# Split-weight slot rotation in the MLP Winograd GEMM, and the buffers and chunk index of the down-projection operand sums

A Trainium2 kernel in Tile, reviewed for correctness before it was run.

## The reference

~~~python
import jax, jax.numpy as jnp
from jax import lax
import numpy as np
import math
D_MODEL = 2048
BATCH = 1
SEQ = 256
DEPTH = 1
N_META = 16
HEAD_DIM = 64
RWKV_HEADS = 16
RWKV_WIDTH = RWKV_HEADS * HEAD_DIM
FOX_HEADS = 16
FOX_WIDTH = FOX_HEADS * HEAD_DIM
DECAY_LORA = 96
AAA_LORA = 96
GATE_LORA = 256
D_FF = -(-8 * D_MODEL // (3 * 256)) * 256
Q_BLOCK = 128
RMS_EPS = 1e-6
GN_EPS = 64e-5
ATTN_SCALE = HEAD_DIM ** -0.5
RWKV_SPLITS = (RWKV_WIDTH, 2 * RWKV_WIDTH, 3 * RWKV_WIDTH,
               3 * RWKV_WIDTH + DECAY_LORA, 3 * RWKV_WIDTH + DECAY_LORA + AAA_LORA)
RWKV_COLS = 3 * RWKV_WIDTH + DECAY_LORA + AAA_LORA + GATE_LORA
FOX_SPLITS = (FOX_WIDTH, 2 * FOX_WIDTH, 3 * FOX_WIDTH)
FOX_COLS = 3 * FOX_WIDTH + FOX_HEADS
N_IN = RWKV_COLS + FOX_COLS + 2 * D_MODEL
F32 = jnp.float32
def _rms(x, g):
    xf = x.astype(F32)
    xf = xf * lax.rsqrt(jnp.mean(xf * xf, axis=-1, keepdims=True) + RMS_EPS)
    return xf.astype(x.dtype) * g
def _wkv7_scan(r, w, k, v, a, b):
    B, L, H, N = r.shape
    def step(S, inp):
        r_t, w_t, k_t, v_t, a_t, b_t = inp
        sa = jnp.einsum('bhvk,bhk->bhv', S, a_t)
        S = (S * w_t[:, :, None, :] + sa[..., None] * b_t[:, :, None, :]
             + v_t[..., None] * k_t[:, :, None, :])
        return S, jnp.einsum('bhvk,bhk->bhv', S, r_t)
    xs = tuple(jnp.swapaxes(t, 0, 1) for t in (r, w, k, v, a, b))
    _, y = lax.scan(step, jnp.zeros((B, H, N, N), F32), xs)
    return jnp.swapaxes(y, 0, 1)
def _rwkv7(z, w0, w2, a0, a2, g2, k_k, k_a, r_k, gn_w, gn_b):
    B, L, _ = z.shape
    r, k, v, wd, ad, gd = jnp.split(z, RWKV_SPLITS, axis=-1)
    w_log = -jax.nn.softplus(-(w0 + jnp.tanh(wd) @ w2).astype(F32)) - 0.5
    decay = jnp.exp(-jnp.exp(w_log))
    a = jax.nn.sigmoid((a0 + ad @ a2).astype(F32))
    g = jax.nn.sigmoid(gd) @ g2
    heads = lambda t: t.reshape(B, L, RWKV_HEADS, HEAD_DIM)
    kk = heads((k * k_k).astype(F32))
    kk = kk / jnp.maximum(jnp.sqrt(jnp.sum(kk * kk, axis=-1, keepdims=True)), 1e-12)
    kf = k.astype(F32) * (1.0 + (a - 1.0) * k_a.astype(F32))
    rh, kh, vh, ah, dh = heads(r.astype(F32)), heads(kf), heads(v.astype(F32)), heads(a), heads(decay)
    y = _wkv7_scan(rh, dh, kh, vh, -kk, kk * ah)
    mu = jnp.mean(y, axis=-1, keepdims=True)
    var = jnp.mean(jnp.square(y - mu), axis=-1, keepdims=True)
    y = (y - mu) * lax.rsqrt(var + GN_EPS)
    y = y * gn_w.astype(F32).reshape(RWKV_HEADS, HEAD_DIM) + gn_b.astype(F32).reshape(RWKV_HEADS, HEAD_DIM)
    y = y + jnp.sum(rh * kh * r_k.astype(F32), axis=-1, keepdims=True) * vh
    return y.reshape(B, L, RWKV_WIDTH).astype(z.dtype) * g
def _fox(z, q_g, k_g, f_bias):
    B, L, _ = z.shape
    q, k, v, fl = jnp.split(z, FOX_SPLITS, axis=-1)
    q = _rms(q.reshape(B, L, FOX_HEADS, HEAD_DIM), q_g)
    k = _rms(k.reshape(B, L, FOX_HEADS, HEAD_DIM), k_g)
    v = v.reshape(B, L, FOX_HEADS, HEAD_DIM)
    log_f = jax.nn.log_sigmoid(fl.astype(F32) + f_bias.astype(F32))
    c = jnp.swapaxes(jnp.cumsum(log_f, axis=1), 1, 2)
    bounds = [(0, N_META)] + [(s, min(s + Q_BLOCK, L)) for s in range(N_META, L, Q_BLOCK)]
    outs = []
    for s, e in bounds:
        sc = jnp.einsum('bqhd,bkhd->bhqk', q[:, s:e], k[:, :e]).astype(F32) * ATTN_SCALE
        sc = sc + c[:, :, s:e, None] - c[:, :, None, :e]
        causal = jnp.arange(s, e)[:, None] >= jnp.arange(e)[None, :]
        p = jax.nn.softmax(jnp.where(causal, sc, -jnp.inf), axis=-1)
        outs.append(jnp.einsum('bhqk,bkhd->bqhd', p.astype(v.dtype), v[:, :e]))
    return jnp.concatenate(outs, axis=1).reshape(B, L, FOX_WIDTH)
def _layer(h, n1, w_in, mu, w0, w2, a0, a2, g2, k_k, k_a, r_k, gn_w, gn_b,
           q_g, k_g, f_bias, w_a, w_b, w_o, n2, w_gu, w_dn):
    xn = _rms(h, n1)
    proj = xn @ w_in
    z_rwkv, z_fox, z_gate = jnp.split(proj, (RWKV_COLS, RWKV_COLS + FOX_COLS), axis=-1)
    z_prev = jnp.pad(z_rwkv, ((0, 0), (1, 0), (0, 0)))[:, :-1]
    z_rwkv = z_rwkv + (z_prev - z_rwkv) * mu
    y_a = _rwkv7(z_rwkv, w0, w2, a0, a2, g2, k_k, k_a, r_k, gn_w, gn_b)
    y_b = _fox(z_fox, q_g, k_g, f_bias)
    gates = jax.nn.sigmoid(z_gate.astype(F32)).astype(h.dtype)
    g_a, g_b = jnp.split(gates, 2, axis=-1)
    merged = g_a * (y_a @ w_a) + g_b * (y_b @ w_b)
    h = h + merged @ w_o
    gate, up = jnp.split(_rms(h, n2) @ w_gu, 2, axis=-1)
    return h + (jax.nn.silu(gate) * up) @ w_dn
def first_inputs(seed: int = 0) -> dict:
    key = jax.random.key(seed)
    ks = jax.random.split(key, 24)
    nrm = lambda k, shape, scale: jax.random.normal(k, shape, F32) * scale
    Dp = DEPTH
    return {
        'x': nrm(ks[0], (BATCH, SEQ, D_MODEL), 1.0),
        'meta_tokens': nrm(ks[1], (N_META, D_MODEL), 1.0),
        'norm1_g': 1.0 + nrm(ks[2], (Dp, D_MODEL), 0.05),
        'w_in': nrm(ks[3], (Dp, D_MODEL, N_IN), D_MODEL ** -0.5),
        'rwkv_mu': jax.random.uniform(ks[4], (Dp, RWKV_COLS), F32, 0.0, 1.0),
        'rwkv_w0': jax.random.uniform(ks[5], (Dp, RWKV_WIDTH), F32, -5.0, -1.0),
        'rwkv_w2': nrm(ks[6], (Dp, DECAY_LORA, RWKV_WIDTH), 0.5 * DECAY_LORA ** -0.5),
        'rwkv_a0': nrm(ks[7], (Dp, RWKV_WIDTH), 0.1),
        'rwkv_a2': nrm(ks[8], (Dp, AAA_LORA, RWKV_WIDTH), 0.5 * AAA_LORA ** -0.5),
        'rwkv_g2': nrm(ks[9], (Dp, GATE_LORA, RWKV_WIDTH), GATE_LORA ** -0.5),
        'rwkv_k_k': 0.85 + nrm(ks[10], (Dp, RWKV_WIDTH), 0.05),
        'rwkv_k_a': 1.0 + nrm(ks[11], (Dp, RWKV_WIDTH), 0.05),
        'rwkv_r_k': nrm(ks[12], (Dp, RWKV_HEADS, HEAD_DIM), 0.1),
        'rwkv_gn_w': 1.0 + nrm(ks[13], (Dp, RWKV_WIDTH), 0.05),
        'rwkv_gn_b': nrm(ks[14], (Dp, RWKV_WIDTH), 0.01),
        'fox_q_norm_g': 1.0 + nrm(ks[15], (Dp, HEAD_DIM), 0.05),
        'fox_k_norm_g': 1.0 + nrm(ks[16], (Dp, HEAD_DIM), 0.05),
        'fox_f_bias': jax.random.uniform(ks[17], (Dp, FOX_HEADS), F32, 1.0, 4.0),
        'w_branch_a': nrm(ks[18], (Dp, RWKV_WIDTH, D_MODEL), RWKV_WIDTH ** -0.5),
        'w_branch_b': nrm(ks[19], (Dp, FOX_WIDTH, D_MODEL), FOX_WIDTH ** -0.5),
        'w_o': nrm(ks[20], (Dp, D_MODEL, D_MODEL), D_MODEL ** -0.5),
        'norm2_g': 1.0 + nrm(ks[21], (Dp, D_MODEL), 0.05),
        'w_gate_up': nrm(ks[22], (Dp, D_MODEL, 2 * D_FF), D_MODEL ** -0.5),
        'w_down': nrm(ks[23], (Dp, D_FF, D_MODEL), D_FF ** -0.5),
    }
def first_block(x, meta_tokens, norm1_g, w_in, rwkv_mu, rwkv_w0, rwkv_w2, rwkv_a0, rwkv_a2,
              rwkv_g2, rwkv_k_k, rwkv_k_a, rwkv_r_k, rwkv_gn_w, rwkv_gn_b, fox_q_norm_g,
              fox_k_norm_g, fox_f_bias, w_branch_a, w_branch_b, w_o, norm2_g, w_gate_up, w_down):
    B = x.shape[0]
    meta = jnp.broadcast_to(meta_tokens.astype(x.dtype)[None], (B, N_META, D_MODEL))
    h = jnp.concatenate([meta, x], axis=1)
    for l in range(DEPTH):
        h = _layer(h, norm1_g[l], w_in[l], rwkv_mu[l], rwkv_w0[l], rwkv_w2[l], rwkv_a0[l],
                   rwkv_a2[l], rwkv_g2[l], rwkv_k_k[l], rwkv_k_a[l], rwkv_r_k[l], rwkv_gn_w[l],
                   rwkv_gn_b[l], fox_q_norm_g[l], fox_k_norm_g[l], fox_f_bias[l], w_branch_a[l],
                   w_branch_b[l], w_o[l], norm2_g[l], w_gate_up[l], w_down[l])
    return h[:, N_META:]
CHUNK = 64
EPS = 1e-6
SB_HEADS = 8
SB_HEAD_DIM = 128
SB_WIDTH = SB_HEADS * SB_HEAD_DIM
MLA_HEADS = 8
MLA_NOPE_DIM = 128
MLA_ROPE_DIM = 64
MLA_QK_DIM = MLA_NOPE_DIM + MLA_ROPE_DIM
MLA_V_DIM = 128
MLA_WIDTH = MLA_HEADS * MLA_V_DIM
Q_LORA_RANK = 512
KV_LORA_RANK = 256
ROPE_THETA = 10000.0
D_MIX = SB_WIDTH + MLA_WIDTH
IN_SPLITS = (SB_WIDTH, SB_WIDTH, SB_WIDTH, SB_WIDTH,
             Q_LORA_RANK, KV_LORA_RANK, MLA_ROPE_DIM, MLA_WIDTH)
D_IN = sum(IN_SPLITS)
def rms_norm(x, w):
    xf = x.astype(jnp.float32)
    y = xf * lax.rsqrt(jnp.mean(xf * xf, axis=-1, keepdims=True) + EPS)
    return (y * w.astype(jnp.float32)).astype(x.dtype)
def rope_tables(positions):
    inv_freq = ROPE_THETA ** (-jnp.arange(0, MLA_ROPE_DIM, 2, dtype=jnp.float32) / MLA_ROPE_DIM)
    ang = positions.astype(jnp.float32)[..., None] * inv_freq
    return jnp.cos(ang), jnp.sin(ang)
def apply_rope(x, cos, sin):
    x1, x2 = jnp.split(x.astype(jnp.float32), 2, axis=-1)
    out = jnp.concatenate([x1 * cos - x2 * sin, x2 * cos + x1 * sin], axis=-1)
    return out.astype(x.dtype)
def to_heads(t, n_heads):
    b, s, _ = t.shape
    return t.reshape(b, s, n_heads, -1).transpose(0, 2, 1, 3)
def from_heads(t):
    b, h, s, d = t.shape
    return t.transpose(0, 2, 1, 3).reshape(b, s, h * d)
def stick_breaking_attention(q, k, v):
    seq, d = q.shape[2], q.shape[3]
    scale = 1.0 / math.sqrt(d)
    outs = []
    for b0 in range(0, seq, Q_BLOCK):
        kl = b0 + Q_BLOCK
        z = jnp.einsum('bhqd,bhkd->bhqk', q[:, :, b0:kl], k[:, :, :kl]).astype(jnp.float32) * scale
        t_idx = b0 + jnp.arange(Q_BLOCK)[:, None]
        s_idx = jnp.arange(kl)[None, :]
        before = s_idx < t_idx
        log_keep = jnp.where(before, jax.nn.log_sigmoid(-z), 0.0)
        later = lax.cumsum(log_keep, axis=3, reverse=True) - log_keep
        a = jnp.where(before, jnp.exp(jax.nn.log_sigmoid(z) + later), 0.0)
        outs.append(jnp.einsum('bhqk,bhkd->bhqd', a.astype(v.dtype), v[:, :, :kl]))
    return jnp.concatenate(outs, axis=2)
def chunk_causal_softmax_attention(q, k, v):
    seq, d = q.shape[2], q.shape[3]
    scale = 1.0 / math.sqrt(d)
    outs = []
    for b0 in range(0, seq, Q_BLOCK):
        kl = b0 + Q_BLOCK
        s_ = jnp.einsum('bhqd,bhkd->bhqk', q[:, :, b0:kl], k[:, :, :kl]).astype(jnp.float32) * scale
        t_chunk = (b0 + jnp.arange(Q_BLOCK))[:, None] // CHUNK
        s_chunk = jnp.arange(kl)[None, :] // CHUNK
        s_ = jnp.where(s_chunk <= t_chunk, s_, -jnp.inf)
        p = jax.nn.softmax(s_, axis=-1)
        outs.append(jnp.einsum('bhqk,bhkd->bhqd', p.astype(v.dtype), v[:, :, :kl]))
    return jnp.concatenate(outs, axis=2)
def hybrid_layer(x, cos, sin, pre_norm_w, w_in, q_norm_w, w_q_up, kv_norm_w, w_kv_up, w_out, post_norm_w):
    b, s, _ = x.shape
    h = rms_norm(x, pre_norm_w)
    proj = h @ w_in
    split_pts = tuple(int(i) for i in np.cumsum(IN_SPLITS)[:-1])
    sb_q, sb_k, sb_v, sb_gate, c_q, c_kv, k_rope, mla_gate = jnp.split(proj, split_pts, axis=-1)
    o_a = from_heads(stick_breaking_attention(to_heads(sb_q, SB_HEADS),
                                              to_heads(sb_k, SB_HEADS),
                                              to_heads(sb_v, SB_HEADS)))
    q_full = (rms_norm(c_q, q_norm_w) @ w_q_up).reshape(b, s, MLA_HEADS, MLA_QK_DIM)
    q_nope, q_rot = jnp.split(q_full, [MLA_NOPE_DIM], axis=-1)
    q_rot = apply_rope(q_rot, cos[:, :, None, :], sin[:, :, None, :])
    kv = (rms_norm(c_kv, kv_norm_w) @ w_kv_up).reshape(b, s, MLA_HEADS, MLA_NOPE_DIM + MLA_V_DIM)
    k_nope, v_mla = jnp.split(kv, [MLA_NOPE_DIM], axis=-1)
    k_rot = apply_rope(k_rope, cos, sin)
    k_rot = jnp.broadcast_to(k_rot[:, :, None, :], (b, s, MLA_HEADS, MLA_ROPE_DIM))
    q_mla = jnp.concatenate([q_nope, q_rot], axis=-1).transpose(0, 2, 1, 3)
    k_mla = jnp.concatenate([k_nope, k_rot], axis=-1).transpose(0, 2, 1, 3)
    o_b = from_heads(chunk_causal_softmax_attention(q_mla, k_mla, v_mla.transpose(0, 2, 1, 3)))
    mixed = jnp.concatenate([o_a * jax.nn.silu(sb_gate), o_b * jax.nn.silu(mla_gate)], axis=-1)
    y = mixed @ w_out
    return x + rms_norm(y, post_norm_w)
def second_inputs(seed: int = 0) -> dict:
    key = jax.random.key(seed)
    ks = jax.random.split(key, 12)
    f32 = jnp.float32
    x = jax.random.normal(ks[0], (BATCH, SEQ, D_MODEL), f32)
    positions = jnp.broadcast_to(jnp.arange(SEQ, dtype=jnp.int32)[None, :], (BATCH, SEQ))
    pre_norm_w = 1.0 + 0.05 * jax.random.normal(ks[1], (DEPTH, D_MODEL), f32)
    w_in = jax.random.normal(ks[2], (DEPTH, D_MODEL, D_IN), f32) * D_MODEL ** -0.5
    q_norm_w = 1.0 + 0.05 * jax.random.normal(ks[3], (DEPTH, Q_LORA_RANK), f32)
    w_q_up = jax.random.normal(ks[4], (DEPTH, Q_LORA_RANK, MLA_HEADS * MLA_QK_DIM), f32) * Q_LORA_RANK ** -0.5
    kv_norm_w = 1.0 + 0.05 * jax.random.normal(ks[5], (DEPTH, KV_LORA_RANK), f32)
    w_kv_up = jax.random.normal(ks[6], (DEPTH, KV_LORA_RANK, MLA_HEADS * (MLA_NOPE_DIM + MLA_V_DIM)), f32) * KV_LORA_RANK ** -0.5
    w_out = jax.random.normal(ks[7], (DEPTH, D_MIX, D_MODEL), f32) * D_MIX ** -0.5
    post_norm_w = 1.0 + 0.05 * jax.random.normal(ks[8], (DEPTH, D_MODEL), f32)
    return {'x': x, 'positions': positions, 'pre_norm_w': pre_norm_w, 'w_in': w_in,
            'q_norm_w': q_norm_w, 'w_q_up': w_q_up, 'kv_norm_w': kv_norm_w, 'w_kv_up': w_kv_up,
            'w_out': w_out, 'post_norm_w': post_norm_w}
def second_block(x, positions, pre_norm_w, w_in, q_norm_w, w_q_up, kv_norm_w, w_kv_up, w_out, post_norm_w):
    cos, sin = rope_tables(positions)
    for i in range(DEPTH):
        x = hybrid_layer(x, cos, sin, pre_norm_w[i], w_in[i], q_norm_w[i], w_q_up[i],
                         kv_norm_w[i], w_kv_up[i], w_out[i], post_norm_w[i])
    return x
def setup_inputs(seed=0):
    out = dict(first_inputs(seed))
    for name, value in second_inputs(seed + 1).items():
        if name != "x":
            out[name + "_2"] = value
    return out
def reference(
    x, meta_tokens, norm1_g, w_in, rwkv_mu, rwkv_w0, rwkv_w2, rwkv_a0, rwkv_a2, rwkv_g2,
    rwkv_k_k, rwkv_k_a, rwkv_r_k, rwkv_gn_w, rwkv_gn_b, fox_q_norm_g, fox_k_norm_g, fox_f_bias,
    w_branch_a, w_branch_b, w_o, norm2_g, w_gate_up, w_down, positions_2, pre_norm_w_2, w_in_2,
    q_norm_w_2, w_q_up_2, kv_norm_w_2, w_kv_up_2, w_out_2, post_norm_w_2,
):
    x = first_block(
        x, meta_tokens, norm1_g, w_in, rwkv_mu, rwkv_w0, rwkv_w2, rwkv_a0, rwkv_a2, rwkv_g2,
        rwkv_k_k, rwkv_k_a, rwkv_r_k, rwkv_gn_w, rwkv_gn_b, fox_q_norm_g, fox_k_norm_g,
        fox_f_bias, w_branch_a, w_branch_b, w_o, norm2_g, w_gate_up, w_down,
    )
    return second_block(
        x, positions_2, pre_norm_w_2, w_in_2, q_norm_w_2, w_q_up_2, kv_norm_w_2, w_kv_up_2,
        w_out_2, post_norm_w_2,
    )
_drawn_inputs = setup_inputs
def setup_inputs(seed=0):
    import zlib
    import numpy as np
    out = dict(_drawn_inputs(seed))
    spreads = {}
    factors = {'rwkv_w2': 5.021,
     'rwkv_a0': 3.316,
     'rwkv_k_k': 4.471,
     'rwkv_k_a': 2.691,
     'rwkv_gn_w': 2.726,
     'rwkv_gn_b': 8.0,
     'fox_q_norm_g': 6.286,
     'fox_k_norm_g': 4.678,
     'q_norm_w_2': 7.92,
     'kv_norm_w_2': 5.388}
    for name, (base, spread) in spreads.items():
        noise = np.random.default_rng([zlib.crc32(name.encode()), seed]).standard_normal(out[name].shape)
        drawn = base * np.exp(spread * noise) if base else spread * noise
        out[name] = __import__('jax').numpy.asarray(drawn.astype(out[name].dtype))
    for name, factor in factors.items():
        out[name] = (out[name] * factor).astype(out[name].dtype)
    return out
~~~

## The kernel before

This version passed the check below.

Parts that the change does not touch are left out, as marked.

~~~python
from contextlib import ExitStack
import numpy as np
import concourse.bass as bass
import concourse.tile as tile
from concourse import mybir
F32 = mybir.dt.float32
F32R = mybir.dt.float32r
I32 = mybir.dt.int32
AF = mybir.ActivationFunctionType
ALU = mybir.AluOpType
AX = mybir.AxisListType
D = 2048
SEQ = 256
META = 16
L = SEQ + META
LP = 288
DFF = 5632
HD = 64
KAPPA = float(np.exp(-0.5))
AHEAD = 300
GATES = ((), (4,), (5,), (6, 7, 0, 1, 2, 3))
BANKS = {"g": 4, "q": 2, "f": 2}
NEG = -1.0e30
BIG = 3.0e38
_VEC = {}
# ... lines 26 to 34 left out
NVEC = _vec_layout()
MAGIC = 12582912.0
# ... lines 37 to 45 left out
TWO_PI = _two_pi_parts()
def _constants():
# ... lines 48 to 55 left out
    c["mmask"] = np.tile(pm < np.arange(32)[None, :], (1, 2)).astype(f)
# ... lines 57 to 85 left out
def prep(i):
    a = {}
    A = np.ascontiguousarray
# ... lines 89 to 102 left out
    parts = {
# ... lines 104 to 106 left out
        "qg": np.tile(np.asarray(i["fox_q_norm_g"])[0], 2)[:, None],
        "kg": np.tile(np.asarray(i["fox_k_norm_g"])[0], 2)[:, None],
# ... lines 109 to 124 left out
    def wA(w, kpc):
        K, N = w.shape
        kt = K // 128
        return A(w.reshape(kt // kpc, kpc, 128, N // 128, 128).transpose(3, 0, 2, 1, 4))
    def wB(w, n=512):
        K, N = w.shape
# ... lines 131 to 147 left out
    a["w_gu"] = wB(np.asarray(i["w_gate_up"])[0])
    a["w_dn"] = wB(np.asarray(i["w_down"])[0])
    w = np.asarray(i["w_in_2"])[0]
    a["w2_qk"] = wA(w[:, :2048], 8)
# ... lines 152 to 166 left out
def body(tc, a, out):
    nc = tc.nc
    V, S, P, G = nc.vector, nc.scalar, nc.tensor, nc.gpsimd
    QD = nc.sync
    PSUM = bass.MemoryType.PSUM
    with ExitStack() as top:
        pool = lambda name, bufs=1, **k: top.enter_context(tc.tile_pool(name=name, bufs=bufs, **k))
# ... lines 174 to 177 left out
        dp = top.enter_context(tc.tile_pool(name="dp", bufs=1, space=bass.MemoryType.DRAM))
        def T(p, shape, tag, dt=F32, bufs=None):
            k = {} if bufs is None else {"bufs": bufs}
            return p.tile(list(shape), dt, tag=tag, name=tag, **k)
        def bank(tag="q"):
            return pg.tile([128, 512], F32, tag=tag, name=tag, bufs=BANKS[tag])
        def split(src, hi, lo):
            S.copy(hi, src)
            V.tensor_tensor(out=lo, in0=src, in1=hi.bitcast(F32), op=ALU.subtract)
        more_raw, latest = [], [None]
        def wload(src, n, m, ahead=AHEAD, dst=None, parts=1, between=None):
            f = n * m
            flip = len(more_raw) == 2 and more_raw[1]
            if len(more_raw) == 2:
                more_raw[1] = not flip
            raw = T(more_raw[0], [128, 1024], "raw2", bufs=3) if flip else T(wp, [128, 1024], "raw", bufs=3)
            hi, lo = dst or (T(wp, [128, 1024], k, F32R, bufs=3) for k in ("hi", "lo"))
            r3 = lambda t: t[:, :f].rearrange("p (n m) -> p n m", m=m)
            with tc.high_priority(offset=ahead):
                for i in range(parts):
                    ns, fs = slice(i * n // parts, (i + 1) * n // parts), slice(i * f // parts, (i + 1) * f // parts)
                    latest[0] = nc.sync.dma_start(r3(raw)[:, ns], src[:, ns])
                    if between and i == 0:
                        between()
                    split(raw[:, fs], hi[:, fs], lo[:, fs])
            return r3(hi), r3(lo)
        now, tasks = [0.0], []
        def pump():
            while True:
                due = [k_ for k_ in tasks if k_[0] <= now[0]]
                if not due:
                    return
                k_ = min(due, key=lambda k_: k_[0])
                try:
                    k_[0] = now[0] + next(k_[1])
                except StopIteration:
                    tasks.remove(k_)
        def spawn(task):
            tasks.append([now[0], task])
            pump()
        def mm(o, l, r, start=True, stop=True, **k):
            P.matmul(o, l, r, start=start, stop=stop, **k)
            now[0] += (12 + int(np.prod(r.shape[1:])) * (1 if r.dtype == F32R else 4) / 2.4) / 1e3
        def tr(o, i, eye):
            P.transpose(o, i, eye)
            now[0] += 0.11
        def mm3(o, l, r, start, stop):
            mm(o, l[0], r[0], start, False)
            mm(o, l[0], r[1], False, False)
            mm(o, l[1], r[0], False, stop)
        def gemm_a(chunks, kpc, x, m, n):
            ps = bank("g")
            nk = len(chunks) * kpc
            for ci, src in enumerate(chunks):
                w = wload(src, kpc, m)
                for j in range(kpc):
                    kt = ci * kpc + j
                    mm3(ps[:m, :n], [t[:, j] for t in w], x(kt), kt == 0, kt == nk - 1)
                    pump()
            return ps[:m, :n]
        def gemm_b(chunks, x, n=512, kt0=0):
            ps = [bank("g") for _ in range(2)]
            nk = 2 * len(chunks)
            for ci, src in enumerate(chunks):
                w = wload(src, 2, n)
                for j in range(2):
                    kt = 2 * ci + j
                    xx = x(kt0 + kt)
                    for t in range(2):
                        sl = slice(128 * t, 128 * t + 128)
                        mm3(ps[t][:, :n], [v[:, sl] for v in xx], [v[:, j] for v in w], kt == 0, kt == nk - 1)
                        pump()
            return [p[:, :n] for p in ps]
        ch = lambda w, g, c0, c1: [w[g, c] for c in range(c0, c1)]
        turn_ = [0, -1]
        def raw_w(src):
            turn_[0] ^= 1
            raw = T(wp, [128, 1024], "raw", bufs=3) if turn_[0] else T(more_raw[0], [128, 1024], "raw2", bufs=3)
            latest[0] = nc.sync.dma_start(raw.rearrange("p (n m) -> p n m", m=512), src)
            return raw
        def halves_w(raw, p, extra):
            i = turn_[1] = (turn_[1] + 1) % 5
            if i % 2 == 0:
                hi, lo = (T(wp, [128, 1024], k, F32R, bufs=3) for k in ("hi", "lo"))
            else:
                hi, lo = extra[:, i - 1], extra[:, i]
            split(raw, hi, lo)
            return tuple(t.rearrange("p (n m) -> p n m", m=512) for t in (hi, lo))
        def sums_x(xs, c, h, p, dst):
            af = T(p, [128, 2, 2, 256], "T", bufs=3)
            for k in range(2):
                hi, lo = xs(c + k * h)
                G.tensor_tensor(out=af[:, k], in0=hi.bitcast(F32), in1=lo.bitcast(F32), op=ALU.add)
            blk = lambda t, k: af[:, k, :, 128 * t:128 * t + 128]
            sf = T(p, [128, 4, 2, 128], "T", bufs=3)
            G.tensor_tensor(out=sf[:, 0], in0=blk(1, 0), in1=blk(1, 1), op=ALU.add)
            G.tensor_tensor(out=sf[:, 1], in0=sf[:, 0], in1=blk(0, 0), op=ALU.subtract)
            G.tensor_tensor(out=sf[:, 2], in0=blk(0, 0), in1=blk(1, 0), op=ALU.subtract)
            G.tensor_tensor(out=sf[:, 3], in0=blk(0, 1), in1=sf[:, 1], op=ALU.subtract)
            split(sf, dst[0], dst[1])
        def gemm_s(c1, c2, xs, sx, p, extra, e0, e1):
            h = len(c1) // 2
            m1, m6, m7, m5 = (bank("g") for _ in range(4))
            m2, m3, m4, m8 = bank("q"), bank("q"), bank("f"), bank("f")
            used = set()
            def prod(ps, l, r, j, stop=False):
                mm3(ps, [v[:, j] for v in l], [v[:, j] for v in r], id(ps) not in used, stop and j == 1)
                used.add(id(ps))
                pump()
            blk = lambda t, c: [v[:, :, 128 * t:128 * t + 128] for v in xs(c)]
            last = max(sx)
            for c in range(h):
                end = c == h - 1
                if c in sx:
                    with tc.high_priority(offset=AHEAD):
                        b12, b11, b22, b21 = (raw_w(v) for v in (c2[c], c1[c], c2[c + h], c1[c + h]))
                        t1, t2, t4 = (T(p, [128, 1024], "T", bufs=3) for _ in range(3))
                        V.tensor_tensor(out=t1, in0=b12, in1=b11, op=ALU.subtract)
                        V.tensor_tensor(out=b12, in0=b22, in1=b12, op=ALU.subtract)
                        V.tensor_tensor(out=t2, in0=b22, in1=t1, op=ALU.subtract)
                        V.tensor_tensor(out=t4, in0=b21, in1=t2, op=ALU.subtract)
                    s_ = [[v[:, k] for v in sx[c]] for k in range(4)]
                    stop = c == last
                    for ps, l, r, st in (
                        (m1, blk(0, c), b11, stop), (m2, blk(0, c + h), b21, False), (m3, s_[3], b22, False),
                        (m5, s_[0], t1, stop), (m7, s_[2], b12, stop), (m6, s_[1], t2, stop), (m4, blk(1, c + h), t4, False),
                    ):
                        with tc.high_priority(offset=AHEAD):
                            r = halves_w(r, p, extra)
                        for j in range(2):
                            prod(ps, l, r, j, st)
                    if stop:
                        S.copy(e0[:, 0], m1)
                        V.tensor_tensor(out=e0[:, 1], in0=m6, in1=e0[:, 0], op=ALU.add)
                        V.tensor_tensor(out=e1[:, 0], in0=m5, in1=e0[:, 1], op=ALU.add)
                        V.tensor_tensor(out=e0[:, 1], in0=m7, in1=e0[:, 1], op=ALU.add)
                        V.tensor_tensor(out=e1[:, 1], in0=m5, in1=e0[:, 1], op=ALU.add)
                    continue
                for src, k, ps in ((c1[c], c, (m2, m4)), (c1[c + h], c + h, (m2, m4)), (c2[c], c, (m3, m8)), (c2[c + h], c + h, (m3, m8))):
                    with tc.high_priority(offset=AHEAD):
                        r = halves_w(raw_w(src), p, extra)
                    for j in range(2):
                        for t in range(2):
                            prod(ps[t], blk(t, k), r, j, end and k >= h)
                    if end and k >= h:
                        e_ = e0 if ps[0] is m2 else e1
                        for t in range(2):
                            V.tensor_tensor(out=e_[:, t], in0=ps[t], in1=e_[:, t], op=ALU.add)
        vec = T(cp, [128, NVEC], "vec")
        nc.sync.dma_start(vec, a["vecs"])
        vc = lambda name, j=0, p=slice(None): vec[p, _VEC[name][0] + j:_VEC[name][0] + j + 1]
        vs = lambda name: vec[:, _VEC[name][0]:sum(_VEC[name])]
        epst = T(cp, [128, 4], "eps")
        V.memset(epst[:, 0:1], 1e-6)
        V.memset(epst[:, 1:2], 64e-5)
        e6, egn = epst[:, 0:1], epst[:, 1:2]
        warm = T(cp, [128, 1], "warm")
        S.activation(warm, e6, AF.Copy)
        ident = T(cp, [128, 128], "ident")
        ones = T(cp, [128, 128], "ones")
        xh = T(xp, [128, 16, L], "X0", F32R)
        xl = T(xp, [128, 16, L], "X1", F32R)
        with ExitStack() as ph:
            x3 = ph.enter_context(tc.tile_pool(name="x3", bufs=1))
            rp = ph.enter_context(tc.tile_pool(name="rp", bufs=1))
            ph.enter_context(tc.manual_schedule(engines={mybir.EngineType.PE}))
            NTMP, RT0 = 7, META - 2
            def tmp():
                return T(rp, [128, 2, L], "t", bufs=NTMP)
            def tmpf(shape):
                return T(rp, shape, "c", bufs=4)
            def tmpo():
                return T(rp, [128, 2, L], "f", bufs=4)
            cst = T(rp, [128, NC1], "cst")
            C = lambda n: cst[:, COFF[n][0]:sum(COFF[n])]
            x4 = lambda: T(rp, [128, 4 * LP], "x4", bufs=4)
            wz = tmpf([128, 512])
            V.memset(wz, 0.0)
            ps = bank()
            for _ in range(3):
                mm(ps, wz[:, :128], wz)
            FIRST = ((0, 112, 0), (112, 96, 0), (208, 128, RT0))
            pf = [bank("g") for _ in FIRST]
            xs_ = []
            def squares(xr):
                S.activation(xr, xr, AF.Square)
# ... lines 364 to 389 left out
            def norm():
                yield 1.5
                ps = bank()
                for j in range(3):
                    mm(ps[:, :L], ones, xs_[j][:, 0], j == 0, False)
                for i in range(4):
                    mm(ps[:, :L], ones, xs_[3][:, i], False, i == 3)
                S.activation(rs, ps[:, :L], AF.Sqrt, bias=e6, scale=1.0 / D)
                V.reciprocal(rs, rs)
# ... lines 399 to 403 left out
                V.tensor_scalar(out=rsn[:, 2:4], in0=rsn[:, 0:2], scalar1=0.5, scalar2=None, op0=ALU.mult)
            spawn(norm())
            rks = T(rp, [128, 8, 2], "rks")
            G.dma_start(rks, a["rks"])
# ... lines 408 to 434 left out
            tw = T(rp, [96, 2, L], "tw", F32R)
            th = tmp()
            S.activation(th[:96, 0], lz[:96], AF.Tanh)
            split(th[:96, 0], tw[:, 0], tw[:, 1])
            fr = slice(96, 112)
            fx = tmp()
# ... lines 441 to 451 left out
            def gate_by_token():
# ... lines 453 to 456 left out
                V.tensor_copy(cq, ps[:, :32].rearrange("p (a b) -> p a b", b=16))
            spawn(gate_by_token())
            lz = T(rp, [128, L], "lz", bufs=2)
            shift(pf[1][:96, :L], 96, 1, lz[:96])
# ... lines 461 to 463 left out
            for j in range(2):
                lz = T(rp, [128, L], "lz", bufs=2)
                shift((pf[2][:, :L - RT0], gd1)[j], 128, 2 + j, lz[:, META:], RT0)
                th = tmp()
                half_tanh(th[:, 0, :SEQ], lz[:, META:], 0.0)
                split(th[:, 0, :SEQ], sg[:, 0, j], sg[:, 1, j])
            ydr = [T(dp, [4, 128, 512], "ydr%d" % k_) for k_ in range(2)]
            def to_units(src, dst, tag):
                ps = bank(tag)
                for j in range(2):
                    for t in range(2):
                        tr(ps[:, 256 * j + 128 * t:256 * j + 128 * t + 128], src[:, t, 128 * j:128 * j + 128], ident)
                ys = tmpf([128, 512])
                S.copy(ys, ps)
# ... lines 478 to 495 left out
            def rwkv(q, kz, rz, vz):
# ... lines 497 to 499 left out
                for dst, sl, tx, hb in ((sgm, 0, tw, 0), (av, 1, ta, 8)):
                    for j in range(2):
                        ps = bank("f")
                        mm3(ps[:, :L], [w[:96, sl, 128 * j:128 * j + 128] for w in wl], [tx[:, 0], tx[:, 1]], True, True)
                        S.activation(dst[:, j], ps[:, :L], AF.Tanh, bias=hv[:, hb + 2 * q + j:hb + 2 * q + j + 1], scale=0.5)
                        yield 0.8
# ... lines 506 to 513 left out
                for j in range(2):
                    for c0, c1 in ((0, 16), (16, 80), (80, 144), (144, 208), (208, 272)):
                        V.tensor_tensor_scan(out=cs[:, j, c0:c1], data0=ones[:, :c1 - c0], data1=sgm[:, j, c0:c1], initial=0.0, op0=ALU.mult, op1=ALU.add)
                V.tensor_tensor(out=sgm, in0=cs, in1=sgm, op=ALU.subtract)
                pinv, pprev = cs, sgm
# ... lines 519 to 534 left out
                ar, bk = (x4().rearrange("p (j t) -> p j t", j=2) for _ in range(2))
                def halves(dst, k_, x0, x1, meta=True):
                    real = lambda x: x[:, :, META:].rearrange("p j (c t) -> p j c t", t=64)
                    for j in range(2):
# ... lines 539 to 543 left out
                halves(ar, 0, kk, pprev)
                halves(ar, 1, rz, pp, False)
                V.scalar_tensor_tensor(out=kk, in0=kk, scalar=-1.0, in1=av, op0=ALU.mult, op1=ALU.mult)
                halves(bk, 0, kk, pinv)
# ... lines 548 to 563 left out
                for e in range(2):
                    V.tensor_tensor(out=gtm.rearrange("p (j e) t -> p e j t", e=2)[:, e], in0=pe[e][:64, :64].rearrange("p (a b) -> p a b", b=32), in1=C("mmask")[:64, :64].rearrange("p (a b) -> p a b", b=32), op=ALU.mult)
                for c2 in range(2):
                    yield 2.0
                    pe = [bank() for _ in range(2)]
                    for c in range(2):
                        s0 = 64 + 128 * (2 * c2 + c)
                        for j in range(2):
                            for e in range(2):
                                o = 256 * j + 128 * c
                                mm(pe[e][:, o:o + 128], bk[rows[e], j, s0:s0 + 128], ar[rows[e], j, s0:s0 + 128])
                    for e in range(2):
                        V.tensor_tensor(out=gt[:, :, 2 * c2:2 * c2 + 2, e], in0=pe[e].rearrange("p (j c t) -> p j c t", j=2, c=2), in1=gm, op=ALU.mult)
                hd_ = T(dp, [36, 32, 32], "hd", bufs=2)
                for d in range(2):
# ... lines 579 to 689 left out
                for c in range(-1, 4):
# ... lines 691 to 736 left out
                    if c >= 0:
                        for e in range(2):
                            for j in range(2):
                                h = 2 * j + e
                                mm(ps[rows[1 - j], 64 * h:64 * h + 64], gt[:, j, c, e, rows[1 - j]], uv[:, c, h], False, True, skip_group_check=True)
                        for j in range(2):
                            S.copy(yn[rows[c % 2], c // 2, 128 * j:128 * j + 128], ps[rows[1 - j], 128 * j:128 * j + 128])
# ... lines 744 to 778 left out
            def fox(q, qn, kn, vz):
# ... lines 780 to 822 left out
                for j in range(2):
# ... lines 824 to 863 left out
                    yb = bank("f")
                    mm(yb[:, :256], vd[:, 128 * j:128 * j + 128], pm, True, False, skip_group_check=True)
                    for e in range(2):
                        mm(yb[64 * e:64 * e + 64, :256], vn[:, 0, 128 * j + 64 * e:128 * j + 64 * e + 64], pts[e][:, 0:256], False, False, skip_group_check=True)
                    for e in range(2):
                        mm(yb[64 * e:64 * e + 64, 128:256], vn[:, 1, 128 * j + 64 * e:128 * j + 64 * e + 64], pts[e][:, 256:384], False, True, skip_group_check=True)
                    S.copy(ys[:, 256 * j:256 * j + 256], yb[:, :256])
                G.dma_start(ydr[1][q], ys)
            gdr = T(dp, [8, 128, 2, 512], "gdr")
            def gate(n):
                ps = gemm_b(ch(a["w_g"], n, 0, 8), xr_)
                g_ = T(wp, [128, 2, 512], "gate", bufs=1)
                for t in range(2):
# ... lines 877 to 879 left out
            for q, gates in enumerate(GATES):
                spawn(rwkv(q, *rwkv_in(q)))
                spawn(fox(q, *fox_in()))
                for n in gates:
                    gate(n)
# ... lines 885 to 889 left out
        def bank2():
            flip[0] ^= 1
            return bank("qf"[flip[0]])
        def nat_to_t(src, hi, lo, kt0, gain=None, banks=None):
            n = src.shape[2] // 128
            for k in range(0, n, 2):
                m = min(2, n - k)
                ps = banks[k // 2] if banks else bank2()
                for j in range(m):
                    for t in range(2):
                        o = 256 * j + 128 * t
                        tr(ps[:, o:o + 128], src[:, t, 128 * (k + j):128 * (k + j) + 128], ident)
                if gain is None:
                    split(ps[:, :256 * m].rearrange("p (a b) -> p a b", b=256), hi[:, kt0 + k:kt0 + k + m], lo[:, kt0 + k:kt0 + k + m])
                    continue
                for j in range(m):
                    kt = kt0 + k + j
                    pj = ps[:, 256 * j:256 * j + 256]
                    S.activation(hi[:, kt], pj, AF.Copy, scale=vc(gain, kt))
                    V.scalar_tensor_tensor(out=lo[:, kt], in0=pj, scalar=vc(gain, kt), in1=hi[:, kt].bitcast(F32), op0=ALU.mult, op1=ALU.subtract)
        def unit(tag, p):
            return T(p, [128, 16, 256], tag, F32R)
        hn = T(yp, [128, 2, D], "Y2")
        with ExitStack() as ph:
            mp = ph.enter_context(tc.tile_pool(name="mp", bufs=2))
# ... lines 915 to 920 left out
            for b in (1, 0):
                w_, u_ = br[b]
                for k in range(2):
                    raw = T(wp, [128, 1024], "raw", bufs=3)
                    nc.sync.dma_start(raw.rearrange("p (q f) -> p q f", f=512), ydr[b][2 * k:2 * k + 2].rearrange("q p f -> p q f"))
                    r3_ = raw.rearrange("p (k t) -> p k t", t=256)
                    split(r3_, u_[:, 0, 4 * k:4 * k + 4], u_[:, 1, 4 * k:4 * k + 4])
                for n in range(4):
                    g_ = T(wp, [128, 2, 512], "gate", bufs=1)
                    G.dma_start(g_, gdr[4 * b + n])
                    ps = gemm_b(ch(w_, n, 0, 4), lambda kt: (u_[:, 0, kt], u_[:, 1, kt]))
                    sl = slice(512 * n, 512 * n + 512)
                    if b == 0:
                        with tc.issue_after(latest[0].ins):
                            nc.sync.dma_start(hn[:, :, sl], a["xn"][:, :, sl])
                    for t in range(2):
                        if b:
# ... lines 938 to 944 left out
            def add_rows(ps, n, stat, p):
                sl = slice(512 * n, 512 * n + 512)
                for t in range(2):
                    V.tensor_tensor(out=hn[:, t, sl], in0=ps[t], in1=hn[:, t, sl], op=ALU.add)
                    if stat is not None:
                        junk = T(p, [128, 512], "junk") if p is mp else T(p, [128, 2, 512], "th", bufs=1)[:, 0]
                        S.activation(junk, hn[:, t, sl], AF.Square, accum_out=stat[:, t, n:n + 1])
            def rstd(stat, tag, n):
                r = T(cp, [128, 2], tag)
                V.tensor_reduce(out=r, in_=stat, axis=AX.X, op=ALU.add)
                S.activation(r, r, AF.Sqrt, bias=e6, scale=1.0 / n)
                V.reciprocal(r, r)
                return r
            gh, gl = unit("X0", xp), unit("X1", xp)
            more_raw.extend((yp, True))
            for n in range(4):
                ps = gemm_b(ch(a["w_o"], n, 0, 8), lambda kt: (mh[:, kt], ml[:, kt]))
                add_rows(ps, n, sq2, mp)
                if n < 3:
                    nat_to_t(hn[:, :, 512 * n:512 * n + 512], gh, gl, 4 * n, "n2")
            r2 = rstd(sq2, "r2", D)
        with ExitStack() as ph:
            fp = ph.enter_context(tc.tile_pool(name="fp", bufs=2))
            order = ph.enter_context(ExitStack())
            order.enter_context(tc.manual_schedule(engines={mybir.EngineType.PE}))
            def later(delay, *args, **k):
                yield delay
                nat_to_t(*args, **k)
            sx = {1: tuple(T(fp, [128, 4, 2, 128], "S1", F32R, bufs=2) for _ in range(2))}
            fgh, fgl = gh, gl
            xg = lambda c: (fgh[:, 2 * c:2 * c + 2], fgl[:, 2 * c:2 * c + 2])
            sums_x(xg, 1, 4, fp, sx[1])
            spawn(later(2.5, hn[:, :, 3 * 512:], gh, gl, 12, "n2", banks=[bank("g"), bank("g")]))
            r2h = T(cp, [128, 2], "r2h")
            r2s = T(cp, [128, 2], "r2s")
            V.tensor_scalar(out=r2h, in0=r2, scalar1=0.5, scalar2=None, op0=ALU.mult)
            V.tensor_tensor(out=r2s, in0=r2, in1=r2h, op=ALU.mult)
            sq3 = T(cp, [128, 2, 4], "sq3")
            units = (("X2", yp), ("Y0", yp), ("Y1", yp)) * 2
            ui = 0
            extra = T(yp, [128, 4, 1024], "X3", F32R)
            for p0, p1 in ((0, 6), (6, 11)):
                hid = []
                for n in range(p0, p1):
                    if (n - p0) % 2 == 0:
                        hid.append(T(units[ui][1], [128, 2, 8, 256], units[ui][0], F32R))
                        ui += 1
                    e0, e1 = T(fp, [128, 2, 512], "e0", bufs=1), T(wp, [128, 2, 512], "gate", bufs=1)
                    gemm_s(ch(a["w_gu"], n, 0, 8), ch(a["w_gu"], 11 + n, 0, 8), xg, sx, fp, extra, e0, e1)
                    th = T(fp, [128, 2, 512], "th", bufs=1)
                    for t in range(2):
                        S.activation(th[:, t], e0[:, t], AF.Tanh, scale=r2h[:, t:t + 1])
                        V.scalar_tensor_tensor(out=th[:, t], in0=th[:, t], scalar=1.0, in1=e0[:, t], op0=ALU.add, op1=ALU.mult)
                        V.scalar_tensor_tensor(out=th[:, t], in0=e1[:, t], scalar=r2s[:, t:t + 1], in1=th[:, t], op0=ALU.mult, op1=ALU.mult)
                    hu = hid[-1]
                    spawn(later(7.0, th, hu[:, 0], hu[:, 1], 4 * ((n - p0) % 2), banks=[bank("g"), bank("g")]))
                last = p1 == 11
                if last:
                    gh, gl = unit("X0", xp), unit("X1", xp)
                xd = lambda c: tuple(hid[c // 4][:, k, 2 * (c % 4):2 * (c % 4) + 2] for k in range(2))
                sd = {1: tuple(T(fp, [128, 4, 2, 128], "S1d", F32R, bufs=2) for _ in range(2))}
                sums_x(xd, 1, p1 - p0, fp, sd[1])
                for n in (0, 2):
                    e0, e1 = T(fp, [128, 2, 512], "e0", bufs=1), T(wp, [128, 2, 512], "gate", bufs=1)
                    gemm_s(ch(a["w_dn"], n, 2 * p0, 2 * p1), ch(a["w_dn"], n + 1, 2 * p0, 2 * p1), xd, sd, fp, extra, e0, e1)
                    for k, e_ in ((n, e0), (n + 1, e1)):
                        add_rows([e_[:, 0], e_[:, 1]], k, sq3 if last else None, fp)
                        if last and n == 0:
                            spawn(later(4.0 + 2 * k, hn[:, :, 512 * k:512 * k + 512], gh, gl, 4 * k, "np", banks=[bank("g"), bank("g")]))
            while tasks:
                now[0] += 0.5
                pump()
            order.close()
            for k in (2, 3):
                nat_to_t(hn[:, :, 512 * k:512 * k + 512], gh, gl, 4 * k, "np")
            r3 = rstd(sq3, "r3", D)
        with ExitStack() as ph:
            bp = ph.enter_context(tc.tile_pool(name="bp", bufs=1))
            cst2 = T(bp, [128, NC2], "cst2")
            G.dma_start(cst2, a["cst2"])
            C2 = lambda n: cst2[:, COFF2[n][0]:sum(COFF2[n])]
            hk = lambda kt: (gh[:, kt], gl[:, kt])
            nat = lambda: T(bp, [128, 2, 512], "nat", bufs=2)
            a3 = lambda shape: T(bp, shape, "a3", bufs=6)
            pos = T(bp, [128, 2], "pos", I32)
            G.dma_start(pos, a["pos"])
            posf = T(bp, [128, 2], "posf")
            V.tensor_copy(posf, pos)
            ang = T(bp, [128, 4, 32], "ang")
            n0, n1 = T(bp, [128, 2, 32], "n0"), T(bp, [128, 2, 32], "n1")
            for t in range(2):
                V.tensor_scalar(out=ang[:, t], in0=C2("freq"), scalar1=posf[:, t:t + 1], scalar2=None, op0=ALU.mult)
            aa = ang[:, 0:2]
            V.tensor_scalar(out=n0, in0=aa, scalar1=INV2PI, scalar2=MAGIC, op0=ALU.mult, op1=ALU.add)
            V.tensor_scalar(out=n0, in0=n0, scalar1=MAGIC, scalar2=None, op0=ALU.subtract)
            V.tensor_scalar(out=n1, in0=n0, scalar1=1.0 / 2048, scalar2=MAGIC, op0=ALU.mult, op1=ALU.add)
            V.tensor_scalar(out=n1, in0=n1, scalar1=MAGIC, scalar2=2048.0, op0=ALU.subtract, op1=ALU.mult)
            V.tensor_tensor(out=n0, in0=n0, in1=n1, op=ALU.subtract)
            for part in TWO_PI:
                for nn in (n1, n0):
                    V.scalar_tensor_tensor(out=aa, in0=nn, scalar=-part, in1=aa, op0=ALU.mult, op1=ALU.add)
            V.tensor_scalar(out=ang[:, 2:4], in0=aa, scalar1=float(np.pi / 2), scalar2=None, op0=ALU.add)
            V.tensor_scalar(out=n0, in0=ang[:, 2:4], scalar1=float(np.pi), scalar2=float(-2 * np.pi), op0=ALU.is_gt, op1=ALU.mult)
            V.tensor_tensor(out=ang[:, 2:4], in0=ang[:, 2:4], in1=n0, op=ALU.add)
            V.tensor_scalar(out=ang, in0=ang, scalar1=3.1415925, scalar2=-3.1415925, op0=ALU.min, op1=ALU.max)
            trig = T(bp, [128, 4, 32], "trig")
            S.activation(trig, ang, AF.Sin)
            cos2 = T(bp, [128, 2, 64], "cos2")
            sin2 = T(bp, [128, 2, 64], "sin2")
            for k in range(2):
                V.tensor_copy(cos2[:, :, 32 * k:32 * k + 32], trig[:, 2:4])
                V.tensor_scalar(out=sin2[:, :, 32 * k:32 * k + 32], in0=trig[:, 0:2], scalar1=2.0 * k - 1.0, scalar2=None, op0=ALU.mult)
            r3b = T(bp, [128, 2, SEQ], "r3b")
            ps = bank2()
# ... lines 1059 to 1065 left out
            V.tensor_scalar(out=r3h, in0=r3, scalar1=0.5, scalar2=None, op0=ALU.mult)
            def latent(ps, n, gain, hi, lo):
                z = nat()[:, :, :n]
                ss = T(bp, [128, 2], "lss", bufs=2)
# ... lines 1070 to 1075 left out
                for t in range(2):
                    V.tensor_scalar(out=z[:, t], in0=z[:, t], scalar1=ss[:, t:t + 1], scalar2=None, op0=ALU.mult)
                nat_to_t(z, hi, lo, 0, gain)
            lat = T(yp, [128, 12, 256], "Y1", F32R)
            cqh, cql, cvh, cvl = lat[:, 0:4], lat[:, 4:8], lat[:, 8:10], lat[:, 10:12]
            ps = gemm_b(ch(a["w2_cq"], 0, 0, 8), hk)
            latent(ps, 512, "qn", cqh, cql)
            ps = gemm_b(ch(a["w2_ckv"], 0, 0, 8), hk, 320)
            latent(ps, 256, "kvn", cvh, cvl)
            def rope(dst, src, nh):
                r4 = lambda x: x.rearrange("p t (h d) -> p t h d", d=64)
                d4, s4 = r4(dst), r4(src)
                sw = r4(nat()[:, :, :nh * 64])
                for t in range(2):
# ... lines 1090 to 1108 left out
            for n in range(2):
                ps = gemm_b(ch(a["w2_v"], n, 0, 8), hk)
                for t in range(2):
                    S.activation(vv[:, 0, t, 512 * n:512 * n + 512], ps[t], AF.Copy, scale=r3[:, t:t + 1])
# ... lines 1113 to 1120 left out
            for jj in range(2):
                w = wload(a["w_kn"][jj].rearrange("p a k m -> p (a k) m"), 8, 128)
                for b in range(4):
# ... lines 1124 to 1126 left out
                    S.copy(qkn[:, 8 + 4 * jj + b], ps[:, :256])
            ps = gemm_b(ch(a["w_qr"], 0, 0, 2), lambda kt: (cqh[:, kt], cql[:, kt]))
            qraw, qrot = T(wp, [128, 2, 512], "gate", bufs=1), nat()
            for t in range(2):
# ... lines 1131 to 1140 left out
            for n in range(2):
                ps = gemm_b(ch(a["w_kvv"], n, 0, 1), lambda kt: (cvh[:, kt], cvl[:, kt]))
                for t in range(2):
                    S.copy(vv[:, 1, t, 512 * n:512 * n + 512], ps[t])
            mx = T(yp, [128, 2, D], "Y1")
            RNG = (slice(0, 128), slice(128, 384))
            def values(at, br, h, scl):
# ... lines 1148 to 1154 left out
                mm(po[:, 0:128], pt[:, 0:128], vv[:, br, 0, sl])
                mm(po[:, 128:256], pt[:, 128:256], vv[:, br, 0, sl], True, False)
                mm(po[:, 128:256], pt[:, 256:384], vv[:, br, 1, sl], False, True)
                o = mx[:, :, 1024 * br + 128 * h:1024 * br + 128 * h + 128]
                p3 = po[:, :256].rearrange("p (a b) -> p a b", b=128)
# ... lines 1160 to 1164 left out
            for h in range(8):
# ... lines 1166 to 1186 left out
                for t in range(2):
                    tq = slice(128 * t, 128 * t + 128)
                    n = 128 + 128 * t
                    mm(ps[:, RNG[t]], qkn[:, h, tq], qkn[:, 8 + h, :n], True, False)
                    mm(ps[:, RNG[t]], qr[:, h // 2, tq], kr[:, h % 2, :n], False, True)
                sm = a3([128, 384])
                st = T(bp, [128, 4, 2], "st", bufs=2)
# ... lines 1194 to 1201 left out
            for n in range(4):
                ps = gemm_b(ch(a["w2_sg"] if n < 2 else a["w2_mg"], n % 2, 0, 8), hk)
                g_ = T(wp, [128, 2, 512], "gate", bufs=1)
                for t in range(2):
# ... lines 1206 to 1211 left out
            for n in range(4):
# ... lines 1213 to 1220 left out
                if n < 3:
                    ps = gemm_b(ch(a["w_out"], n, 0, 8), xm)
                    for t in range(2):
                        finish(t, ps[t])
# ... lines 1225 to 1232 left out
                for t in range(2):
# ... lines 1234 to 1241 left out
                    for m in range(4):
                        sl = slice(512 * m, 512 * m + 512)
                        V.scalar_tensor_tensor(out=yy[:, t, sl], in0=yy[:, t, sl], scalar=r4, in1=hn[:, t, sl], op0=ALU.mult, op1=ALU.add)
                        nc.sync.dma_start(out[0, 128 * t:128 * t + 128, sl], yy[:, t, sl])
                        sl = slice(512 * n, 512 * n + 512)
def kernel(**inputs):
    import concourse.bacc as bacc
    from concourse.bass_utils import run_bass_kernel_spmd
    nc = bacc.Bacc("TRN2", target_bir_lowering=False, num_devices=1)
    arrays, aps = {}, {}
    for name, v in prep(inputs).items():
        arrays["in_" + name] = v
        aps[name] = nc.dram_tensor("in_" + name, v.shape, mybir.dt.from_np(v.dtype), kind="ExternalInput").ap()
    out = nc.dram_tensor("out_0_dram", (1, SEQ, D), F32, kind="ExternalOutput").ap()
    with tile.TileContext(nc, schedule_with_timeline_sim=True) as tc:
        body(tc, aps, out)
    r = run_bass_kernel_spmd(nc, [arrays], core_ids=[0])
    return r.results[0]["out_0_dram"]
~~~

## The change

The change gives the up-projection a sixth pair of split-weight buffers, `hi2`/`lo2`, so that weight splitting can run further ahead of the PE. To pay for the space, the down-projection's Winograd operand sums move from their own `S1d` tiles into the same `hi2`/`lo2` slots. The down-projection therefore runs with `six=False` and rotates over five pairs. The Winograd step of the down-projection moves from chunk 1 to chunk 3, and the deferred transposes are delayed slightly.

~~~diff
--- before.py
+++ after.py
@@ -254,14 +254,18 @@
             turn_[0] ^= 1
             raw = T(wp, [128, 1024], "raw", bufs=3) if turn_[0] else T(more_raw[0], [128, 1024], "raw2", bufs=3)
             latest[0] = nc.sync.dma_start(raw.rearrange("p (n m) -> p n m", m=512), src)
             return raw
-        def halves_w(raw, p, extra):
-            i = turn_[1] = (turn_[1] + 1) % 5
+        def halves_w(raw, p, extra, six):
+            i = turn_[1] = (turn_[1] + 1) % 6
+            if i == 1 and not six:
+                i = turn_[1] = 2
             if i % 2 == 0:
                 hi, lo = (T(wp, [128, 1024], k, F32R, bufs=3) for k in ("hi", "lo"))
+            elif i == 1:
+                hi, lo = (T(p, [128, 1024], k, F32R, bufs=1) for k in ("hi2", "lo2"))
             else:
-                hi, lo = extra[:, i - 1], extra[:, i]
+                hi, lo = extra[:, i - 3], extra[:, i - 2]
             split(raw, hi, lo)
             return tuple(t.rearrange("p (n m) -> p n m", m=512) for t in (hi, lo))
         def sums_x(xs, c, h, p, dst):
             af = T(p, [128, 2, 2, 256], "T", bufs=3)
@@ -274,9 +278,9 @@
             G.tensor_tensor(out=sf[:, 1], in0=sf[:, 0], in1=blk(0, 0), op=ALU.subtract)
             G.tensor_tensor(out=sf[:, 2], in0=blk(0, 0), in1=blk(1, 0), op=ALU.subtract)
             G.tensor_tensor(out=sf[:, 3], in0=blk(0, 1), in1=sf[:, 1], op=ALU.subtract)
             split(sf, dst[0], dst[1])
-        def gemm_s(c1, c2, xs, sx, p, extra, e0, e1):
+        def gemm_s(c1, c2, xs, sx, p, extra, e0, e1, six=True):
             h = len(c1) // 2
             m1, m6, m7, m5 = (bank("g") for _ in range(4))
             m2, m3, m4, m8 = bank("q"), bank("q"), bank("f"), bank("f")
             used = set()
@@ -302,9 +306,9 @@
                         (m1, blk(0, c), b11, stop), (m2, blk(0, c + h), b21, False), (m3, s_[3], b22, False),
                         (m5, s_[0], t1, stop), (m7, s_[2], b12, stop), (m6, s_[1], t2, stop), (m4, blk(1, c + h), t4, False),
                     ):
                         with tc.high_priority(offset=AHEAD):
-                            r = halves_w(r, p, extra)
+                            r = halves_w(r, p, extra, six)
                         for j in range(2):
                             prod(ps, l, r, j, st)
                     if stop:
                         S.copy(e0[:, 0], m1)
@@ -314,9 +318,9 @@
                         V.tensor_tensor(out=e1[:, 1], in0=m5, in1=e0[:, 1], op=ALU.add)
                     continue
                 for src, k, ps in ((c1[c], c, (m2, m4)), (c1[c + h], c + h, (m2, m4)), (c2[c], c, (m3, m8)), (c2[c + h], c + h, (m3, m8))):
                     with tc.high_priority(offset=AHEAD):
-                        r = halves_w(raw_w(src), p, extra)
+                        r = halves_w(raw_w(src), p, extra, six)
                     for j in range(2):
                         for t in range(2):
                             prod(ps[t], blk(t, k), r, j, end and k >= h)
                     if end and k >= h:
@@ -996,22 +1000,22 @@
                         S.activation(th[:, t], e0[:, t], AF.Tanh, scale=r2h[:, t:t + 1])
                         V.scalar_tensor_tensor(out=th[:, t], in0=th[:, t], scalar=1.0, in1=e0[:, t], op0=ALU.add, op1=ALU.mult)
                         V.scalar_tensor_tensor(out=th[:, t], in0=e1[:, t], scalar=r2s[:, t:t + 1], in1=th[:, t], op0=ALU.mult, op1=ALU.mult)
                     hu = hid[-1]
-                    spawn(later(7.0, th, hu[:, 0], hu[:, 1], 4 * ((n - p0) % 2), banks=[bank("g"), bank("g")]))
+                    spawn(later(8.0, th, hu[:, 0], hu[:, 1], 4 * ((n - p0) % 2), banks=[bank("g"), bank("g")]))
                 last = p1 == 11
                 if last:
                     gh, gl = unit("X0", xp), unit("X1", xp)
                 xd = lambda c: tuple(hid[c // 4][:, k, 2 * (c % 4):2 * (c % 4) + 2] for k in range(2))
-                sd = {1: tuple(T(fp, [128, 4, 2, 128], "S1d", F32R, bufs=2) for _ in range(2))}
-                sums_x(xd, 1, p1 - p0, fp, sd[1])
+                sd = {3: tuple(T(fp, [128, 1024], k, F32R, bufs=1).rearrange("p (s k t) -> p s k t", s=4, t=128) for k in ("hi2", "lo2"))}
+                sums_x(xd, 3, p1 - p0, fp, sd[3])
                 for n in (0, 2):
                     e0, e1 = T(fp, [128, 2, 512], "e0", bufs=1), T(wp, [128, 2, 512], "gate", bufs=1)
-                    gemm_s(ch(a["w_dn"], n, 2 * p0, 2 * p1), ch(a["w_dn"], n + 1, 2 * p0, 2 * p1), xd, sd, fp, extra, e0, e1)
+                    gemm_s(ch(a["w_dn"], n, 2 * p0, 2 * p1), ch(a["w_dn"], n + 1, 2 * p0, 2 * p1), xd, sd, fp, extra, e0, e1, six=False)
                     for k, e_ in ((n, e0), (n + 1, e1)):
                         add_rows([e_[:, 0], e_[:, 1]], k, sq3 if last else None, fp)
                         if last and n == 0:
-                            spawn(later(4.0 + 2 * k, hn[:, :, 512 * k:512 * k + 512], gh, gl, 4 * k, "np", banks=[bank("g"), bank("g")]))
+                            spawn(later(6.0 + 2 * k, hn[:, :, 512 * k:512 * k + 512], gh, gl, 4 * k, "np", banks=[bank("g"), bank("g")]))
             while tasks:
                 now[0] += 0.5
                 pump()
             order.close()
~~~

## The check

The check is the build for the chip, then a run in the instruction-level simulator with its race detector on. The run must end, and the outputs must be finite and agree with the reference within bounds. The ways it can end:

A. it passes
B. a data race: two accesses to the same memory (SBUF, PSUM or DRAM) that nothing orders, a PSUM bank conflict among them
C. a semaphore race: a wait that different increments can meet, or an increment or clear that is not ordered with a wait and can change what the wait sees
D. deadlock or hang: instructions wait on each other for ever, whether the build finds the cycle, the simulator stops, or the run times out
E. NaN or inf turns up in an output or on the way
F. wrong values: finite, but they differ from the reference by more than the check allows
G. a read of memory that was never written or still holds another tile's data, or an access out of bounds
H. the build refuses the kernel: no space, an operand or instruction that the hardware rules do not allow, or a check of the builder such as low-precision accumulation
I. the chip stops the program with an error

## The review, before the run

**Slot rotation.** With `six=True`, `i` runs 0 to 5. Values 0, 2 and 4 take `hi`/`lo` (bufs=3), and 1 takes `hi2`/`lo2` (bufs=1). Value 3 takes `extra[:, 0]`, `extra[:, 1]`, and 5 takes `extra[:, 2]`, `extra[:, 3]`. Indices `i - 3` and `i - 2` stay in range. With `six=False` the order is 0, 2, 3, 4, 5, so `hi2` is never taken while the sums live there. Safe.

**`hi2`/`lo2` lifetime.** The previous tenant is the last `i == 1` weight of the up-projection, whose matmuls precede the sums. The sums are last read at chunk 3 of the `n = 2` down GEMM. The next pass's `i == 1` split waits for that. PE order is fixed and the earlier weights need no `hi2`, so no slot cycle appears. Safe.

**Space and shape.** `S1d` held 2 × 4 KiB per partition, and `hi2` plus `lo2` hold the same. The `rearrange` gives [128, 4, 2, 128], which matches `sf` and `v[:, k]`. Safe.

**PSUM.** `m1`, `m6`, `m7` and `m5` are now first written about 32 µs into a down GEMM: three chunks of 16 products at about 0.68 µs each. Transposes delayed by 8 µs have used and freed their two `g` banks by then. Each bank starts one group through `used`. In the down-projection chunk 3 is not the final chunk for h = 5 or h = 6, so `e0`/`e1` are written before the closing additions. Safe.

**Operand sums: who writes `hid` and when.** Each `n` fills four K-tiles, or two chunks, so chunk c comes from `n - p0 = c // 2`. The write is not emitted at the `spawn`. `later` yields 8.0 first, and its `nat_to_t` is traced only after `mm` calls have advanced `now[0]` by 8 µs. `sums_x` follows the last `spawn` directly, and no matmul lies between. At that point the chunks of the last `n` have not been written in the trace.

`sums_x(xd, 3, p1 - p0, ...)` reads `xs(c + k * h)`.

- Pass (0, 6), h = 6: it reads chunks 3 and 9. Chunk 9 is `n - p0 = 4`, transposed during the GEMM of n = 5. Safe.
- Pass (6, 11), h = 5: it reads chunks 3 and 8. Chunk 8 is `n - p0 = 4`, so n = 10, the last one. `xd(8)` is `hid[2][:, k, 0:2]`. The pending task for n = 10 writes it, with `kt0 = 4 * ((10 - 6) % 2) = 0`.

In the second pass, `G.tensor_tensor(out=af[:, k], in0=hi.bitcast(F32), in1=lo.bitcast(F32), op=ALU.add)` therefore reads a `Y1` tile before any instruction has written it. Tile can only make the later transpose wait for this read; it cannot reverse the two. The slot's previous tenant is the first pass's `hid[2]`, so the bytes are another tile's data. Without a check, the second-pass sums would be finite and wrong.

The old code used chunk 1, whose partner was chunk 7 for h = 6 and chunk 6 for h = 5. Both come from `n - p0 = 3`, already transposed in either pass. The move to chunk 3 is what breaks the second pass.

The direct products are unaffected. Chunk 0 takes about 10.8 µs, so the task runs inside it, and chunks 8 and 9 are first read by matmuls later. The longer delays only need to stay below that time, and they do.

**Least trust:** the second-pass `sums_x` read of chunk 8. The simulator should refuse it as bytes of an earlier tile. The build could instead stop because a read reaches a tile that has no slot yet.

A 3%, B 2%, C 1%, D 9%, E 3%, F 6%, G 67%, H 8%, I 1%

Forecast: G

## The result

The version read memory that it had not written, or went out of bounds.

~~~text
RuntimeError: Attempt to read data for sbuf tensor Y1_13293 (id: 1719) accessed memory that's potentially conflicting with
  - Y1_10414 (line 181, 
~~~

## The repair

A later version passed the same check. Against the failing version:

~~~diff
--- before.py
+++ after.py
@@ -1000,20 +1000,20 @@
                         S.activation(th[:, t], e0[:, t], AF.Tanh, scale=r2h[:, t:t + 1])
                         V.scalar_tensor_tensor(out=th[:, t], in0=th[:, t], scalar=1.0, in1=e0[:, t], op0=ALU.add, op1=ALU.mult)
                         V.scalar_tensor_tensor(out=th[:, t], in0=e1[:, t], scalar=r2s[:, t:t + 1], in1=th[:, t], op0=ALU.mult, op1=ALU.mult)
                     hu = hid[-1]
                     spawn(later(8.0, th, hu[:, 0], hu[:, 1], 4 * ((n - p0) % 2), banks=[bank("g"), bank("g")]))
                 last = p1 == 11
                 if last:
                     gh, gl = unit("X0", xp), unit("X1", xp)
                 xd = lambda c: tuple(hid[c // 4][:, k, 2 * (c % 4):2 * (c % 4) + 2] for k in range(2))
-                sd = {3: tuple(T(fp, [128, 1024], k, F32R, bufs=1).rearrange("p (s k t) -> p s k t", s=4, t=128) for k in ("hi2", "lo2"))}
-                sums_x(xd, 3, p1 - p0, fp, sd[3])
+                sd = {2: tuple(T(fp, [128, 1024], k, F32R, bufs=1).rearrange("p (s k t) -> p s k t", s=4, t=128) for k in ("hi2", "lo2"))}
+                sums_x(xd, 2, p1 - p0, fp, sd[2])
                 for n in (0, 2):
                     e0, e1 = T(fp, [128, 2, 512], "e0", bufs=1), T(wp, [128, 2, 512], "gate", bufs=1)
                     gemm_s(ch(a["w_dn"], n, 2 * p0, 2 * p1), ch(a["w_dn"], n + 1, 2 * p0, 2 * p1), xd, sd, fp, extra, e0, e1, six=False)
                     for k, e_ in ((n, e0), (n + 1, e1)):
                         add_rows([e_[:, 0], e_[:, 1]], k, sq3 if last else None, fp)
                         if last and n == 0:
                             spawn(later(6.0 + 2 * k, hn[:, :, 512 * k:512 * k + 512], gh, gl, 4 * k, "np", banks=[bank("g"), bank("g")]))
             while tasks:
                 now[0] += 0.5
~~~

## Why

The fault is the chunk index in the down-projection sums:

`sd = {3: tuple(T(fp, [128, 1024], k, F32R, bufs=1)...`
`sums_x(xd, 3, p1 - p0, fp, sd[3])`

`sums_x` reads `xs(c + k * h)` for k = 0 and 1, so it reads chunks 3 and 3 + h, with h = `p1 - p0`. In pass (0, 6) these are chunks 3 and 9. In pass (6, 11) they are chunks 3 and 8.

Each up-projection step fills four K-tiles, which is two chunks, so chunk c comes from step `n - p0 = c // 2`. Chunks 8 and 9 both come from step 4. In the first pass step 4 is followed by step 5. In the second pass, n runs from 6 to 10, so step 4 is n = 10, the last.

A step does not write its chunks when it is spawned. `later` begins with `yield delay`, and its `nat_to_t` is traced only once `now[0]`, which `mm`, `tr` and the closing `while tasks` loop advance, has moved on by 8.0. In the first pass the matmuls of n = 5 do that for step 4. In the second pass nothing between the last `spawn` and `sums_x` advances the clock.

The second pass's reads of chunk 8 in `sums_x` are therefore traced before the deferred `nat_to_t` that would fill it. Tile tracks dependencies in traced order, so it can make the later write wait for the read, but it cannot put the write first.

The tensor in the message fits. `units` is `X2, Y0, Y1` twice, so the third `hid` tile of each pass has tag `Y1`. In the second pass `xd(8)` is `hid[8 // 4]`, that is `hid[2]`, a `Y1` tile no instruction has yet written. Its memory last belonged to the first pass's `hid[2]`. The simulator refused the read: `Attempt to read data for sbuf tensor Y1_13293 (id: 1719) accessed memory that's potentially conflicting with` `Y1_10414`.

The repair changes two lines, so that the key and the argument become 2. `sums_x` now reads chunks 2 and 8 in the first pass, and 2 and 7 in the second. Chunk 8 in the first pass is step 4, transposed during step 5. Chunk 7 in the second pass is step 3 (n = 9), transposed during n = 10. Every source chunk is written before it is read, so this cures the fault and does not merely quiet the check. `gemm_s` follows without further change, because it takes the chunk from `c in sx` and `last = max(sx)`.

The old index 1 was safe for the same reason: its partners were 7 and 6, both step 3. Index 2 is the largest that works, since index 3 reaches the last step when h = 5.

The sixth pair, the `six` flag, the move of the sums into `hi2`/`lo2` and the longer delays all remain in the passing version, so by themselves they do not cause this failure. The old delay of 7.0 would have left the same read early (not run).

The message is cut off and names no reading instruction. That the reader is `sums_x` follows from the code: the matmuls reach chunk 8 only after three chunks of products, about 32 µs, well past the 8 µs delay. How the build gave a slot to a tile whose first traced access is a read is not shown.

## On a chip

On a chip the harm would be real: the GpSimd additions would take the first pass's hidden values as chunk 8, so `sf[:, 0]`, `sf[:, 1]` and `sf[:, 3]`, and with them `m5`, `m6` and `m3`, would be wrong in the second pass, with nothing shown that would raise an error. This rests on the order in the code and on the overlap that the tool reports; no chip run is shown.

## The review in hindsight

The review named the cause, the chunk, the tag `Y1`, the earlier tenant and the letter. The deciding step was to work out both values of h: chunk 9 comes from a step that is not the last in the first pass, while chunk 8 comes from the last step in the second. It joined that to the fact that `later` yields before it emits its transposes, and that no matmul stands between the last `spawn` and `sums_x`.

It also compared the old index 1, whose partners 7 and 6 both come from step 3, which showed that the move to 3 was what broke the order. Its closing of the `hi2`/`lo2` rotation, the space and the PSUM banks agrees with the passing version, which keeps all of them with the Winograd step one chunk earlier.

It left open whether the build or the simulator would object first. The run settled that: the read was refused in the simulator.

## What to carry to other kernels

Where work is deferred by a generator or a task queue, the write stands in the program where the task resumes, not where it is spawned. When a change moves an index that selects a deferred result, work out for every trip and every loop length which task produces it, and what advances the queue before the read. An index that is safe for one pass length can reach the newest, still pending result in a shorter pass. Tile orders conflicting accesses as they are traced, so it cannot move a write that comes later in the trace ahead of the read that needs it.
